# A change to a kernel

A Trainium2 kernel in raw Bass. Each change is traced through the code before it is run; then its result is given, and at the end why.

## The inputs

From the reference program:

~~~python
D_MODEL = 1024
BATCH = 1
SEQ = 256
DEPTH = 2
GRID_W = 64
CTX_LEN = 256
EPS = 1e-6
ROPE_THETA = 10000.0
F32 = jnp.float32
A_HEADS = 4
A_QK_DIM = 64
A_V_DIM = 2 * A_QK_DIM
A_WIDTH = A_HEADS * A_V_DIM
A_PROJ = 2 * (A_HEADS * 2 * A_QK_DIM) + A_WIDTH
Q_BLOCK = 128
B_HEADS = 8
B_HEAD = 64
B_WIDTH = B_HEADS * B_HEAD
B_DECAY_LORA = 64
B_AAA_LORA = 64
B_GATE_LORA = 128
B_GN_EPS = 64e-5
B_PROJ = 3 * B_WIDTH + B_DECAY_LORA + B_AAA_LORA + B_GATE_LORA
C_HEADS = 8
C_HEAD = 64
C_WIDTH = C_HEADS * C_HEAD
C_GROUPS = 2
C_REP = C_HEADS // C_GROUPS
C_STATE = 128
C_CONV = 5
C_CHUNK = 128
C_CONV_DIM = C_WIDTH + 2 * C_GROUPS * C_STATE
C_PROJ = C_WIDTH + C_CONV_DIM + 2 * C_HEADS
D_HEADS = 4
D_KEY = 64
D_VAL = 128
D_WIDTH = D_HEADS * D_VAL
D_GATE_LORA = 16
D_GATE_TAU = 16.0
D_CHUNK = 64
D_PROJ = 2 * D_HEADS * D_KEY + 2 * D_WIDTH + D_GATE_LORA
MLP_HIDDEN = 4 * D_MODEL
EVEN_IN = A_PROJ + B_PROJ
ODD_IN = C_PROJ + D_PROJ
MIX_WIDTH = A_WIDTH + B_WIDTH
def setup_inputs(seed=0):
    out = dict(first_inputs(seed))
    for name, value in second_inputs(seed + 1).items():
        if name != "x":
            out[name + "_2"] = value
    return out
def setup_inputs(seed=0):
    import zlib
    import numpy as np
    out = dict(_drawn_inputs(seed))
    spreads = {}
    factors = {'l0_norm1': 3.296,
     'l0_lam_q1': 4.634,
     'l0_lam_q2': 64.0,
     'l0_lam_k2': 4.171,
     'l0_subln': 10.654,
     'l0_w2_f': 8.0,
     'l0_w2_b': 8.0,
     'l0_a0': 8.0,
     'l0_k_k': 10.434,
     'l0_k_a': 3.922,
     'l0_lnx_w': 7.284,
     'l0_lnx_b': 43.844,
     'l1_conv_b': 6.772,
     'l1_d_skip': 200.0,
     'l1_ssm_norm': 28.752,
     'l1_gk_b_f': 8.0,
     'l1_gk_b_b': 8.0,
     'l1_gla_norm': 43.996,
     'sink_2': 8.0,
     'l0_norm2': 3.631,
     'l1_norm2': 5.185,
     'l1_dt_bias_f': 26.616,
     'l1_dt_bias_b': 29.624,
     'l1_a_log_b': 26.816,
     'l1_a_log_f': 8.0}
    for name, (base, spread) in spreads.items():
        noise = np.random.default_rng([zlib.crc32(name.encode()), seed]).standard_normal(out[name].shape)
        drawn = base * np.exp(spread * noise) if base else spread * noise
        out[name] = __import__('jax').numpy.asarray(drawn.astype(out[name].dtype))
    for name, factor in factors.items():
        out[name] = (out[name] * factor).astype(out[name].dtype)
    return out
~~~

## The kernel

This version passes the check below. Parts that the changes do not touch are left out, as marked.

~~~python
from contextlib import ExitStack
import numpy as np
import concourse.bass as bass
from concourse import mybir
F32 = mybir.dt.float32
F32R = mybir.dt.float32r
I32 = mybir.dt.int32
ALU = mybir.AluOpType
ACT = mybir.ActivationFunctionType
LOG_EXP = "natural_log_exp_and_others"
AX_X = mybir.AxisListType.X
P = 128
D = 1024
KT = D // P
LAT = 256
TOK = 512
CH = 128
NCH = TOK // CH
HID = 4096
FF = 2816
SLOTS = 4
SW = 256
# ... lines 23 to 62 left out
        low = (j // (2 * b) == i // (2 * b)) & ((j // b) % 2 == 1) & ((i // b) % 2 == 0)
        high = (j // (2 * b) == i // (2 * b)) & ((j // b) % 2 == 0) & ((i // b) % 2 == 1)
# ... lines 65 to 118 left out
ROWS = [
    [("c", 8), ("c_ctx", 8), ("l0_mod_b", 48), ("l0_norm1", 8), ("l0_norm2", 8), ("l0_mu", 14), ("l0_w0_f", 4),
     ("l0_w0_b", 4), ("l0_a0", 4), ("l0_k_k", 4), ("l0_k_a", 4), ("l0_r_k", 4), ("l0_lnx_w", 4), ("l0_lnx_b", 4),
     ("l0_subln", 1)],
    [("l1_mod_b", 48), ("l1_norm1", 8), ("l1_norm2", 8), ("l1_conv_w", 40), ("l1_conv_b", 8), ("l1_ssm_norm", 4),
     ("l1_gk_b_f", 2), ("l1_gk_b_b", 2), ("l1_gla_norm", 1)],
# ... lines 125 to 136 left out
        self.net, self.nc, self.name, self.sems = net, net.nc, name, []
    def sem(self, what):
        s = self.nc.alloc_semaphore(f"{self.name}_{what}")
        self.sems.append(s)
        return s
# ... lines 142 to 155 left out
        self.net.cleared = self.sems
class Chain:
    def __init__(self, engine, sem):
        self.engine, self.sem, self.n = engine, sem, 0
# ... lines 160 to 170 left out
    def __init__(self, loops, tail, slot, kts=(KT,) * SLOTS, depth=1):
        self.loops, self.tail, self.slot, self.kts, self.depth = loops, tail, slot, kts, depth
# ... lines 173 to 180 left out
    n, count = SLOTS * a.loops + a.tail, SLOTS * (a.loops + b.loops) + a.tail + b.tail
# ... lines 182 to 195 left out
        self.nc, self.ins, self.out, self.cleared = nc, ins, out, []
        self.log_exp_loaded = False
        self.places, self.at = {}, -(-nc.sbuf_base // 32) * 32
# ... lines 199 to 203 left out
        self.XT = sb("XT", [P, KT, TOK])
        self.HT = sb("HT", [P, KT, TOK])
# ... lines 206 to 223 left out
        self.SC = sb("SC", [P, 9240])
# ... lines 225 to 229 left out
        self.ps = [ctx.enter_context(nc.psum_tensor(f"bank{b}", [P, 512], F32)) for b in range(8)]
# ... lines 231 to 242 left out
    def low(self, s, kt, m):
        return self.RINGR[:, s, kt * SW + m * P:kt * SW + m * P + P]
    def ring_half(self, ring, s, m, kts):
        return ring[:, s, 0:kts * SW].rearrange("p (t m) -> p t m", m=SW)[:, :, m * P:m * P + P]
    def high(self, s, m):
        at = (2 * (s % 2) + m) * KT * P
        return self.SCR[:, at:at + KT * P].rearrange("p (t m) -> p t m", m=P)
# ... lines 250 to 258 left out
def feed(net, sp, w, used, following, straight=False):
# ... lines 260 to 279 left out
    def __init__(self, high, low, whole=None):
        self.high, self.low, self.whole = high, low, whole
# ... lines 282 to 284 left out
    high, low = net.high(s, m)[:, kt, :], net.low(s, kt, m)
# ... lines 286 to 289 left out
class Modulation:
    FIRST, ALL = 8, 48
    def __init__(self, net, ctx):
        self.net, self.nc = net, net.nc
        self.summed, self.copied, self.folded = (ctx.enter_context(net.nc.semaphore(f"mod_{what}"))
# ... lines 295 to 297 left out
        self.rows = net.SC[:, 8700:8956]
        self.sums = net.ps[7][:, 0:SW]
# ... lines 300 to 310 left out
    def add(self, pe, n, first):
        if n > first:
            self.fold(pe, n - 1, first)
        s = n % SLOTS
        pe.wait_ge(self.net.ring_loaded[s], 16 * (n // SLOTS + 1) + self.base[s])
        for i in range(2):
            for j in range(4):
                kt, group = 4 * i + j, slice(32 * j, 32 * j + 32)
                last = self.nc.tensor.matmul(self.sums[group, :], self.c[:, kt, :],
                                             self.net.RING[:, s, SW * kt:SW * kt + SW], start=(i == 0), stop=(i == 1))
        last.then_inc(self.summed, 1)
    def copy(self, act, n):
        act.wait_ge(self.summed, n + 1)
        if n:
            act.wait_ge(self.folded, n)
        act.activation(self.rows, self.sums, ACT.Copy).then_inc(self.copied, 1)
    def fold(self, pe, n, first):
        pe.wait_ge(self.copied, n + 1)
        for m in range(2):
            last = self.nc.tensor.matmul(self.columns[:, 2 * (n - first) + m, :], self.rows[:, P * m:P * m + P],
                                         self.net.const(C_FOLD, 2), start=True, stop=True)
        last.then_inc(self.folded, 1)
# ... lines 333 to 335 left out
        count, layer, of = 2 * (last + 1 - first), 2 * first // 48, 2 * (first - stage_first)
# ... lines 337 to 341 left out
        net, gain, at = self.net, COL[f"l{layer}_norm{half + 1}"], 48 * layer + 24 * half + 8
# ... lines 343 to 346 left out
    def __init__(self, net, st, name, w, x, before=None, parted=False, banks=8):
        self.net, self.w, self.x, self.before, self.parted, self.banks = net, w, x, before, parted, banks
        self.first_bank = (before.first_bank + before.tiles) % banks if before else 0
        self.high_ready, self.split_ready, self.used, self.taken = (
            st.sem(f"{name}_{what}") for what in ("high_ready", "split_ready", "used", "taken"))
# ... lines 352 to 357 left out
    def bank(self, q, m, tokens=None):
# ... lines 359 to 367 left out
    def high(self, act, q, m):
        net, s = self.net, q % SLOTS
        if m == 0:
            act.wait_ge(net.ring_loaded[s], 16 * (q // SLOTS + 1) + self.base[s])
        if q >= SLOTS:
            act.wait_ge(self.used, 2 * (q - SLOTS) + m + 1)
        elif self.before:
            last = self.before.total - 1 - (self.before.total - 1 - q) % SLOTS
            act.wait_ge(self.before.used, 2 * last + m + 1)
        act.activation(net.high4(s, m)[:, 0:self.w.kts[s], :], net.ring_half(net.RING, s, m, self.w.kts[s]),
                       ACT.Copy).then_inc(self.high_ready, 1)
    def low(self, dve, q, m):
        net, s = self.net, q % SLOTS
        whole, low = (net.ring_half(ring, s, m, self.w.kts[s]) for ring in (net.RING, net.RINGR))
        dve.wait_ge(self.high_ready, 2 * q + m + 1)
        net.nc.vector.tensor_tensor(low, whole, net.high4(s, m)[:, 0:self.w.kts[s], :].bitcast(F32),
                                    ALU.subtract).then_inc(self.split_ready, 1)
    def ready(self, pe, q, m):
        tile = self.tile(q, m)
        pe.wait_ge(self.split_ready, 2 * q + m + 1)
        if q % self.w.depth == 0:
            if tile >= self.banks:
                pe.wait_ge(self.taken, self.released(tile - self.banks))
            elif self.before:
                pe.wait_ge(self.before.taken, self.before.released(self.before.tiles - self.before.banks + tile))
    def passes(self, q, m, kt, tokens, start=None, stop=None):
        net, s, depth, bank = self.net, q % SLOTS, self.w.depth, self.bank(q, m, tokens)
        at = sum(self.w.kts[s - s % depth:s]) + kt
        start = at == 0 if start is None else start
        stop = q % depth == depth - 1 and kt == self.w.kts[s] - 1 if stop is None else stop
        high, low = net.high4(s, m)[:, kt, :], net.low(s, kt, m)
        x_high, x_low = self.x.high[:, at, tokens], self.x.low[:, at, tokens]
        net.nc.tensor.matmul(bank[:, tokens], high, x_high, start=start, stop=False)
        net.nc.tensor.matmul(bank[:, tokens], high, x_low, start=False, stop=False)
        return net.nc.tensor.matmul(bank[:, tokens], low, x_high, start=False, stop=stop)
    def half(self, pe, q, m, tokens, wait=None):
        self.ready(pe, q, m)
        for kt in range(self.w.kts[q % SLOTS]):
# ... lines 406 to 412 left out
        self.net, self.layer, self.half = net, layer, half
        name = f"lead{layer}{half}"
        self.lat_done, self.squared, self.summed, self.rstd_ready, self.scaled, self.high_ready, self.split_ready = (
            st.sem(f"{name}_{what}") for what in ("lat_done", "squared", "summed", "rstd_ready", "scaled",
                                                  "high_ready", "split_ready"))
        self.pool_own, self.act_own = st.sem(f"{name}_pool_own"), st.sem(f"{name}_act_own")
        self.sums, self.square = net.LORA[:, 0, :], net.LORA[:, 1, :]
        self.rstd, self.total = net.SC[:, 8192:8704], net.ps[6]
# ... lines 421 to 441 left out
        net, link = self.net, Chain(act, self.act_own)
# ... lines 443 to 452 left out
    def shift(self, t, j):
        return self.net.MOD[:, 48 * self.layer + 24 * self.half + t, j:j + 1]
    def scale(self, dve, t, j):
        net, tokens = self.net, self.TOKENS[j]
# ... lines 457 to 459 left out
    def low(self, dve, t, j):
        net, tokens = self.net, self.TOKENS[j]
        dve.wait_ge(self.high_ready, KT * j + t + 1)
        net.nc.vector.scalar_tensor_tensor(net.HR[:, t, tokens], net.HT[:, t, tokens], self.shift(t, j),
                                           net.OR[:, t, tokens].bitcast(F32), ALU.add,
                                           ALU.subtract).then_inc(self.split_ready, 1)
# ... lines 466 to 474 left out
def first_mlp_stage(net, w_out, w_ups, w_downs, w_in, in_order, in_widths):
    nc = net.nc
    HT, PT, OT = net.HT[:, :, :], net.PT[:, :, :], net.OT[:, :, :]
    HR, PR, OR = net.HR[:, :, :], net.PR[:, :, :], net.OR[:, :, :]
    normed = Operand(OR, HR)
    hidden = Operand(PR[:, 0:16, :], PR[:, 16:32, :], PT[:, 16:32, :])
    everything = slice(0, TOK)
    lats, rest = Lead.TOKENS
    with Stage(net, "first_mlp") as st:
# ... lines 484 to 573 left out
            def highs(n):
                if n < len(slots):
                    part, q = slots[n]
                    for m in range(2):
                        part.high(act, q, m)
# ... lines 579 to 603 left out
        def _(dve):
            link = Chain(dve, own)
            def lows(n):
                if n < len(slots):
                    part, q = slots[n]
                    for m in range(2):
                        part.low(dve, q, m)
# ... lines 611 to 669 left out
class OddInputs:
    def __init__(self, net, st, odd):
        self.net, self.odd, self.ssd, self.gla = net, odd, SsdMemory(net), GlaMemory(net)
# ... lines 673 to 678 left out
        split = net.PR[:, 28:30, :].rearrange("p t m -> p (t m)")
        self.high, self.low = (split[:, n:n + 384].rearrange("p (t m) -> p t m", m=48) for n in (0, 384))
# ... lines 681 to 688 left out
        self.sums = ([v.rearrange("p (s m) -> p s m", m=LAT) for v in whole] +
                     [net.PT[:, t:t + n, LAT:TOK] for t, n in ((20, 2), (22, 2), (10, 1), (11, 1))])
# ... lines 691 to 693 left out
        net, nc, ssd = self.net, self.net.nc, self.ssd
# ... lines 695 to 734 left out
        net, ssd = self.net, self.ssd
# ... lines 736 to 759 left out
        net, width = self.net, self.ssd.widths[t]
# ... lines 761 to 771 left out
    def lows(self, dve, link, d):
        low = self.gla.low
        for t in range(2):
            dve.wait_ge(self.gate_raw, 2 * d + t + 1)
            dve.wait_ge(self.gate_abs, 2 * d + t + 1)
            dve.tensor_scalar(low[:, t, :], self.gate_bank(t), self.bias(d, t), 0.0, ALU.add,
                              ALU.min).then_inc(self.gate_low, 1)
        dve.wait_ge(self.gate_low, 2 * d + 2)
    def sum_logs(self, dve, link, d):
        low, cum = self.gla.low, self.gla.cum[:, d]
# ... lines 782 to 791 left out
        net, ssd = self.net, self.ssd
# ... lines 793 to 838 left out
class Renewal:
    def __init__(self, net, st, name, y_gains, gains, y=None):
        self.net, self.y, self.y_gains, self.gains = net, y, y_gains, gains
# ... lines 842 to 846 left out
        self.sums, self.sums_2 = net.G2[:, 0:LAT], net.G2[:, LAT:2 * LAT]
# ... lines 848 to 869 left out
        nc.tensor.matmul(total, ones, self.sums, start=True, stop=False)
# ... lines 871 to 889 left out
        def low(t):
            dve.wait_ge(self.high_ready, t + 1)
            vector.scalar_tensor_tensor(self.net.HR[:, t, 0:LAT], x[t], self.gains[t],
                                        self.net.OR[:, t, 0:LAT].bitcast(F32), ALU.mult,
                                        ALU.subtract).then_inc(self.split_ready, 1)
# ... lines 895 to 907 left out
    def highs(self, act, between={}):
        for t in range(KT):
            act.wait_ge(self.renewed, t + 1)
            act.activation(self.net.OR[:, t, 0:LAT], self.x[t], ACT.Copy, scale=self.gains[t]).then_inc(self.high_ready, 1)
            act.activation(self.squares[t], self.x[t], ACT.Square).then_inc(self.x_squared, 1)
            if t in between:
                between[t]()
# ... lines 915 to 927 left out
class Recall:
    def __init__(self, net, st):
        self.net = net
        (self.rows_in, self.turned, self.copied, self.squared, self.summed_up, self.summed, self.root_ready) = (
            st.sem(f"memory_{what}") for what in ("rows_in", "turned", "copied", "squared", "summed_up", "summed",
                                                  "root_ready"))
        self.rows = net.XT[:, :, LAT:TOK]
        self.raw, self.sums = net.HT[:, :, LAT:TOK], net.G2[:, LAT:2 * LAT]
# ... lines 936 to 950 left out
    def copy(self, act, f):
        act.wait_ge(self.turned, f + 1)
        act.activation(self.raw[:, f, :], self.net.ps[6 + f % 2][:, 0:LAT], ACT.Copy).then_inc(self.copied, 1)
# ... lines 954 to 972 left out
        into = SecondMemory(self.net).memory_root
        act.wait_ge(self.summed, 1)
        link(act.activation(into, self.net.ps[7][:, 0:LAT], ACT.Ln, scale=1.0 / D, bias=self.net.eps(EPS)))
        act.activation(into, into, ACT.Exp, scale=-0.5).then_inc(self.root_ready, 1)
class RecallSplit:
    def __init__(self, net, st, layer):
        self.net, self.mem = net, SecondMemory(net)
        self.gains = [net.par("g_mem_2", KT * layer + t) for t in range(KT)]
        self.high_ready, self.split_ready = st.sem(f"memory{layer}_high_ready"), st.sem(f"memory{layer}_split_ready")
    def high(self, act, t):
        act.activation(self.net.XR[:, t, LAT:TOK], self.mem.memory[:, t, :], ACT.Copy,
                       scale=self.gains[t]).then_inc(self.high_ready, 1)
    def low(self, dve, t):
        dve.wait_ge(self.high_ready, t + 1)
        self.net.nc.vector.scalar_tensor_tensor(self.net.OR[:, t, LAT:TOK], self.mem.memory[:, t, :], self.gains[t],
                                                self.net.XR[:, t, LAT:TOK].bitcast(F32), ALU.mult,
                                                ALU.subtract).then_inc(self.split_ready, 1)
class SecondInput(Part):
# ... lines 991 to 995 left out
    def products(self, pe, renewal, recall_split):
        lats = slice(0, LAT)
        self.x = self.of_memory
        for q in range(2):
            for m in range(2):
                if q == 0 and m == 0:
                    self.ready(pe, q, m)
                    for kt in range(KT):
                        pe.wait_ge(recall_split.split_ready, 1 + kt)
                        step = self.passes(q, m, kt, lats)
                        if kt == 4:
                            renewal.sum_first(pe)
                    step.then_inc(self.used, 1)
                else:
                    self.half(pe, q, m, lats)
        self.x = self.of_x
        rows_side_by_side(pe, self, 2, renewal.split_ready, slots=1)
        for q in range(3, 7):
            for m in range(2):
                self.half(pe, q, m, lats)
                if q == 4 and m == 0:
                    renewal.sum_second(pe)
# ... lines 1018 to 1040 left out
class Runner:
    def __init__(self, run):
        self.slots = [(part, q) for part in run for q in range(part.total)]
    def highs(self, act, n):
        if n < len(self.slots):
            part, q = self.slots[n]
            for m in range(2):
                part.high(act, q, m)
    def lows(self, dve, n):
        if n < len(self.slots):
            part, q = self.slots[n]
            for m in range(2):
                part.low(dve, q, m)
def second_mlp_stage(net, w_out, w_up, w_down, w_in, following):
    nc, mem = net.nc, SecondMemory(net)
    HT, PT, OT = net.HT[:, :, :], net.PT[:, :, :], net.OT[:, :, :]
    HR, PR, OR, XR = net.HR[:, :, :], net.PR[:, :, :], net.OR[:, :, :], net.XR[:, :, :]
    lats, rest = slice(0, LAT), slice(LAT, TOK)
    gains = lambda name, layer: [net.par(name, KT * layer + t) for t in range(KT)]
    with Stage(net, "second_mlp") as st:
        mixed = Part(net, st, "out1", w_out, Operand(HR[:, :, lats], OR[:, :, lats], OT[:, :, lats]), banks=6)
        normed = Operand(OR[:, :, lats], HR[:, :, lats])
# ... lines 1063 to 1226 left out
class LatentLead:
# ... lines 1228 to 1263 left out
    def shift(self, t):
        return self.net.MOD[:, 48 * self.layer + 24 * self.half + t, 0:1]
    def highs(self, act, between={}):
        for t in range(KT):
            act.wait_ge(self.scaled, t + 1)
            act.activation(self.net.OR[:, t, 0:LAT], self.net.HT[:, t, 0:LAT], ACT.Identity,
                           bias=self.shift(t)).then_inc(self.high_ready, 1)
            if t in between:
                between[t]()
# ... lines 1273 to 1286 left out
class SecondMixers:
# ... lines 1288 to 1423 left out
    def on_act(self, act, between={}):
# ... lines 1425 to 1436 left out
        def copy(u):
            act.wait_ge(self.turned, u + 1)
            if u >= 4:
                act.wait_ge(self.out_ready, u // 2 - 1)
            act.activation(mem.prob_t[:, u % 4, :], self.turned_bank(u)[:, :], ACT.Copy).then_inc(self.copied_by_act, 1)
# ... lines 1442 to 1486 left out
    def on_dve(self, dve, link):
# ... lines 1488 to 1525 left out
        def copy(u):
            dve.wait_ge(self.turned, u + 1)
            if u >= 4:
                dve.wait_ge(self.out_ready, u // 2 - 1)
            nc.vector.tensor_copy(mem.prob_t[:, u % 4, :], self.turned_bank(u)[:, :]).then_inc(self.copied_by_dve, 1)
# ... lines 1531 to 1559 left out
def second_layer_stage(net, layer, w_out, w_ffn_in, w_ffn_out, w_in, following):
    nc, mem = net.nc, SecondMemory(net)
    PT, OT = net.PT[:, :, :], net.OT[:, :, :]
    HR, PR, OR, XR = net.HR[:, :, :], net.PR[:, :, :], net.OR[:, :, :], net.XR[:, :, :]
# ... lines 1564 to 1571 left out
    with Stage(net, f"second_layer{layer}") as st:
        out = Part(net, st, "out", w_out, Operand(HR[:, :, lats], OR[:, :, lats], OT[:, :, lats]), banks=6)
        normed = Operand(OR[:, :, lats], HR[:, :, lats])
# ... lines 1575 to 1592 left out
        turned, copied, stored = st.sem("turned"), [st.sem(f"copied{a}") for a in range(2)], st.sem("stored")
# ... lines 1594 to 1615 left out
        def _(pe):
# ... lines 1617 to 1648 left out
            else:
                fed.sum_first(pe)
                for t in range(KT):
# ... lines 1652 to 1654 left out
                    for a in range(2):
                        step = nc.tensor.transpose(net.ps[a + 2 * (t // 4)][:, P * (t % 4):P * (t % 4) + P],
                                                   net.XT[:, t, P * a:P * a + P], net.const(C_IDENT))
                        if t % 4 == 3:
                            step.then_inc(turned, 1)
        @st.scalar
        def _(act):
# ... lines 1662 to 1671 left out
            for n, t in enumerate(order):
                act.wait_ge(group_scaled, n + 1)
                act.activation(out.x.high[:, t], out.x.whole[:, t], ACT.Copy).then_inc(group_high, 1)
            for n, (part, q) in enumerate(runner.slots):
# ... lines 1676 to 1681 left out
                for m in range(2):
                    if part is out:
                        act.wait_ge(out.used, 2 * q + m + 1)
                        if out.tile(q, m) >= KT - 2:
                            mixed.square_last(act, m, out.bank(q, m)[:, lats])
                        act.activation(PT[:, 2 * q + m, lats], out.bank(q, m)[:, lats], ACT.Copy).then_inc(out.taken, 1)
# ... lines 1688 to 1693 left out
                    elif part is down and q % part.w.depth == part.w.depth - 1:
                        act.wait_ge(down.used, 2 * q + m + 1)
# ... lines 1696 to 1698 left out
                        act.activation(OT[:, tile, lats], down.bank(q, m)[:, lats], ACT.Copy).then_inc(down.taken, 1)
# ... lines 1700 to 1715 left out
            if last:
                for n in range(2):
                    act.wait_ge(turned, 2 * n + 2)
                    act.activation(rows[:, 1, 512 * n:512 * n + 512], net.ps[1 + 2 * n][:, :],
                                   ACT.Copy).then_inc(copied[1], 1)
        @st.vector
        def _(dve):
# ... lines 1723 to 1740 left out
            for n, (part, q) in enumerate(runner.slots):
# ... lines 1742 to 1745 left out
                for m in range(2):
                    if part is gates and q % 2 == 0:
                        dve.wait_ge(gates.used, 2 * q + m + 1)
# ... lines 1749 to 1752 left out
                    elif part is gates:
                        low, top, whole = (v[:, q - 1 + m, :] for v in (hidden.low, hidden.high, hidden.whole))
                        dve.wait_ge(gates.used, 2 * q + m + 1)
# ... lines 1756 to 1768 left out
                if n == at_in - 1:
                    fed.renew(dve, link, {} if last else {2: lambda: runner.lows(dve, at_in + 2)})
                    if not last:
                        for m in range(2):
                            inward.take(dve, 0, m, fed)
                        runner.lows(dve, at_in + 3)
            if last:
                for n in range(2):
                    dve.wait_ge(turned, 2 * n + 1)
                    nc.vector.tensor_copy(rows[:, 0, 512 * n:512 * n + 512], net.ps[2 * n][:, :]).then_inc(copied[0], 1)
def first_stage(net, mod, w_in):
    nc, ins, n_first = net.nc, net.ins, mod.FIRST
    rows = net.PT[:, 31, 0:3 * P].rearrange("p (g m) -> p g m", m=P)
# ... lines 1782 to 1787 stand in the diff
    HT, HR, OR = net.HT[:, :, :], net.HR[:, :, :], net.OR[:, :, :]
# ... lines 1789 to 1801 stand in the diff
        shifted_by_dve, shifted_by_act, high_ready, split_ready = (
            st.sem("shifted_by_dve"), st.sem("shifted_by_act"), st.sem("high_ready"), st.sem("split_ready"))
        lam_exp, lam_sums, own, act_own = st.sem("lam_exp"), st.sem("lam_sums"), st.sem("dve_own"), st.sem("act_own")
# ... lines 1805 to 1810 stand in the diff
            for n, name in enumerate(("x", "ctx")):
                for t in range(2):
                    sp.dma_start(tokens[:, 2 * n + t, :], ins[name][0, P * t:P * t + P, :]).then_inc(x_in[2 * n + t], 16)
            for k, n in enumerate(slots):
# ... lines 1815 to 1820 stand in the diff
            w1 = ins["l1_w_in"]
            for at, col in ((0, 1536), (16, 3088)):
                sp.dma_start(net.WDG[:, :, at:at + 16],
                             w1[:, col:col + 16].rearrange("(t k) m -> k t m", k=P)).then_inc(late_in, 16)
# ... lines 1825 to 1827 left out
        def _(pool):
            pool.memset(mod.c, 0.0).then_inc(zeroed, 1)
            pool.memset(net.WF[:, :, :, :], 0.0).then_inc(zeroed, 1)
            small = [(net.LORA[0:64, 0, :], ins["l0_w2_f"]), (net.LORA[0:64, 1, :], ins["l0_w2_b"]),
                     (net.LORA[64:128, 0, :], ins["l0_a2"]), (net.G2[:, :], ins["l0_g2"]),
                     (net.GUP[:, 0, :], ins["l1_gk_up_f"]), (net.GUP[:, 1, :], ins["l1_gk_up_b"])]
            for n, name in enumerate(("l1_dt_bias_f", "l1_dt_bias_b", "l1_a_log_f", "l1_a_log_b",
                                      "l1_d_skip")):
                small.append((net.HEADROW[:, 8 * n:8 * n + 8], ins[name].partition_broadcast(P)))
            small.append((net.SINKROW[:, :], ins["sink_2"].rearrange("a b -> (a b)").partition_broadcast(P)))
            for n, name in enumerate(("l0_lam_q1", "l0_lam_k1", "l0_lam_q2", "l0_lam_k2")):
                small.append((net.LAMROW[:, n, :], ins[name].partition_broadcast(P)))
            pool.wait_ge(zeroed, 2)
# ... lines 1841 to 1843 left out
            for layer in range(2):
                for g in range(4):
                    o = 64 * (g % 2)
                    pool.dma_start(net.WF[o:o + 64, layer, g // 2, o:o + 64],
                                   ins["w_fourier_2"][layer, g]).then_inc(smalls_in, 16)
            pool.wait_ge(smalls_in, 16 * (len(small) + 8))
        @st.tensor
        def _(pe):
            ident = net.const(C_IDENT)
            def add(k):
                pe.wait_ge(slot_in[k % 3], 16 * (k // 3 + 1))
                if k:
                    pe.wait_ge(mod.copied, k)
                for i in range(2):
                    for j in range(4):
                        kt, group = 4 * i + j, slice(32 * j, 32 * j + 32)
                        last = nc.tensor.matmul(mod.sums[group, :], mod.c[:, kt, :], landing[k % 3][:, SW * kt:SW * kt + SW],
                                                start=(i == 0), stop=(i == 1))
                last.then_inc(mod.summed, 1)
            def fold(k):
                pe.wait_ge(mod.copied, k + 1)
# ... lines 1865 to 1936 stand in the diff
                if q == 8:
                    pe.wait_ge(aff_ready, KT // 2)
                    pe.wait_ge(rows_in[1], 16 * n_late_rows)
                    turn_rows(1, net.ps[6])
                elif q == 9:
                    pe.wait_ge(cols_ready, 2)
                    turn_rows(2, net.ps[6])
        @st.scalar
        def _(act):
            link = Chain(act, act_own)
            def highs(q):
# ... lines 1948 to 1966 stand in the diff
                act.wait_ge(normed, t + 1)
                for j, at in parts:
                    h = HT[:, t, at:at + LAT]
                    act.activation(h, h, ACT.Identity, scale=net.AFF[:, 0, t, j:j + 1],
                                   bias=net.MOD[:, t, j:j + 1]).then_inc(shifted_by_act, 1)
                act.wait_ge(shifted_by_dve, p + 1)
# ... lines 1973 to 1982 stand in the diff
                act.activation(mod.c[:, :, n], net.ps[6][:, 8 * n:8 * n + 8], ACT.Silu).then_inc(c_ready, 1)
            net.log_exp_loaded = False
            load_log_exp(net, act)
            for t in range(NCH):
                act.wait_ge(x_in[t], 16)
# ... lines 1988 to 2012 stand in the diff
                for m in range(2):
                    act.wait_ge(part.used, 2 * q + m + 1)
                    act.activation(net.PT[:, 2 * q + m, :], part.bank(q, m)[:, :], ACT.Copy).then_inc(part.taken, 1)
# ... lines 2016 to 2019 left out
        def _(dve):
            link = Chain(dve, own)
            def lows(q):
                if q < part.total:
                    for m in range(2):
                        part.low(dve, q, m)
            def take_rows(g, bank):
                r = sum(count for _, count in ROWS[g])
                dve.wait_ge(rows_turned, g + 1)
                nc.vector.tensor_copy(net.PAR[:, P * g:P * g + r], bank[:, 0:r]).then_inc(cols_ready, 1)
            def modulate(p):
                dve.wait_ge(mod.folded, 2 * p + 2)
                b, n1 = COL["l0_mod_b"], COL["l0_norm1"] + 2 * p
                wide = lambda at: net.PAR[:, at:at + 2].unsqueeze(2).to_broadcast([P, 2, 2])
                nc.vector.tensor_tensor(net.MOD[:, 2 * p:2 * p + 2, :], sections[:, 4 * p:4 * p + 2, :], wide(b + 2 * p), ALU.add)
                link(nc.vector.tensor_tensor(net.MOD[:, 8 + 2 * p:10 + 2 * p, :], sections[:, 4 * p + 2:4 * p + 4, :],
                                             wide(b + 8 + 2 * p), ALU.add))
# ... lines 2037 to 2043 stand in the diff
                    h = HT[:, 2 * p, at:at + LAT]
# ... lines 2045 to 2070 stand in the diff
            nc.vector.tensor_scalar(net.DER[:, 14:28], mu, -1.0, 1.0, ALU.mult, ALU.add)
            k_a = net.PAR[:, COL["l0_k_a"]:COL["l0_k_a"] + 4]
            nc.vector.tensor_scalar(net.DER[:, 28:32], k_a, -1.0, 1.0, ALU.mult, ALU.add)
            nc.vector.tensor_scalar(net.DER[:, 32:33], net.par("l0_subln"), 1.0 - LAM_INIT, None, ALU.mult)
            for q in range(part.total):
                if q >= 2:
                    lows(q + 2)
# ... lines 2078 to 2091 left out
def diff_prepare_stage(net, mod):
    nc = net.nc
    values = net.SC[:, 0:2048].rearrange("p (t m) -> p t m", m=512)
    part = net.SC[:, 2048:2048 + 2 * LAT].rearrange("p (b m) -> p b m", m=LAT)
    with Stage(net, "diff_prepare") as st:
        rotated, added, turned, own = st.sem("rotated"), st.sem("added"), st.sem("turned"), st.sem("dve_own")
# ... lines 2098 to 2102 left out
        def _(pe):
# ... lines 2104 to 2108 left out
            for t in range(NCH):
# ... lines 2110 to 2112 left out
                last.then_inc(turned, 1)
        @st.scalar
        def _(act):
            for t in range(NCH):
                act.wait_ge(turned, t + 1)
# ... lines 2118 to 2129 left out
def diff_attention_stage(net, mod, first_slot, last_slot):
# ... lines 2131 to 2140 left out
    with Stage(net, "diff_attention") as st:
        scored, max_ready, exp_ready = st.sem("scored"), st.sem("max_ready"), st.sem("exp_ready")
        mixed_ready, turned, turned_copied = st.sem("mixed_ready"), st.sem("turned"), st.sem("turned_copied")
# ... lines 2144 to 2239 left out
        def _(dve):
# ... lines 2241 to 2248 left out
            def shift(t):
                f = net.PT[:, 12 + t, :]
                dve.wait_ge(damped, t + 1)
                nc.vector.scalar_tensor_tensor(f, near[t], net.DER[:, t:t + 1], f, ALU.mult, ALU.add)
# ... lines 2253 to 2293 left out
def group_norm_stage(net, name, groups, n, eps, adds=(), mod=None, slot=None):
    nc = net.nc
    with Stage(net, name) as st:
        squared, summed, rstd_ready = st.sem("squared"), st.sem("summed"), st.sem("rstd_ready")
# ... lines 2298 to 2402 left out
def rwkv_prepare_stage(net, mod, first_slot, last_slot):
# ... lines 2404 to 2407 left out
    square, norm = net.HT[:, 0:4, :], net.OT[:, 4:8, :]
    a_in, norm_in = ([net.ps[n][:, :] for n in banks] for banks in ((1, 2, 3, 1), (2, 3, 1, 6)))
    decay_in, turned_in = ([net.ps[n][:, :] for n in banks] for banks in ((4, 5, 6, 0), (4, 5, 0, 2)))
    with Stage(net, "rwkv_prepare") as st:
        own, act_own = st.sem("dve_own"), st.sem("act_own")
        tanh_ready, a_summed, a_ready = st.sem("tanh_ready"), st.sem("a_summed"), st.sem("a_ready")
        squared, normed, floor_ready, root_ready = (st.sem("squared"), st.sem("normed"), st.sem("floor_ready"),
# ... lines 2415 to 2417 left out
        turned = st.sem("turned")
# ... lines 2419 to 2589 left out
def rwkv_chunks_stage(net, d):
# ... lines 2591 to 2606 left out
    with Stage(net, f"rwkv_chunks{d}") as st:
# ... lines 2608 to 2617 left out
        def _(pe):
            def products(n, cp):
# ... lines 2620 to 2758 left out
        def _(dve):
# ... lines 2760 to 2781 left out
            for j, c in enumerate(chunks):
# ... lines 2783 to 2787 left out
                if j < 7:
# ... lines 2789 to 2791 left out
                    sums = net.ps[2][:, 0:256].rearrange("p (t m) -> p t m", t=4)
# ... lines 2793 to 2805 left out
def rwkv_finish_stage(net, mod, first_slot, last_slot, following):
# ... lines 2807 to 2811 left out
    rstd = net.PT[:, 8:12, :]
# ... lines 2813 to 2934 left out
def odd_scan_stage(net):
# ... lines 2936 to 2948 left out
    with Stage(net, "odd_scan") as st:
# ... lines 2950 to 2955 left out
        turned, tokens_ready = st.sem("turned"), st.sem("tokens_ready")
        shifted, exped, k_scaled = st.sem("shifted"), st.sem("exped"), st.sem("k_scaled")
        @st.tensor
        def _(pe):
# ... lines 2960 to 3007 left out
            def products(c):
                for g in range(2):
                    last = nc.tensor.matmul(net.ps[2 + c][:, P * g:P * g + P], net.PT[:, 8 + g, CH * c:CH * c + CH],
                                            net.PT[:, 10 + g, CH * c:CH * c + CH], start=True, stop=True)
                last.then_inc(cb_ready, 1)
# ... lines 3013 to 3140 left out
        def _(dve):
# ... lines 3142 to 3180 left out
            def shift_halves(d):
                cum, shift, mids = gla.cum[:, d], gla.shift[:, d], cross[d][1]
# ... lines 3183 to 3191 left out
            def shift_cross(d):
                cum, shift, edge = gla.cum[:, d], gla.shift[:, d], cross[d][2]
# ... lines 3194 to 3201 left out
            def shift_end(d):
                qh, cum, shift, end = cross[d][0][0], gla.cum[:, d], gla.shift[:, d], cross[d][3]
# ... lines 3204 to 3244 left out
def gla_scan_stage(net, following):
# ... lines 3246 to 3254 left out
    with Stage(net, "gla_scan") as st:
        att_raw, att_ready = st.sem("att_raw"), st.sem("att_ready")
        turned, ktok_ready, state_summed, state_ready = (st.sem("turned"), st.sem("ktok_ready"), st.sem("state_summed"),
# ... lines 3258 to 3468 left out
def program(nc, ins, out):
    with ExitStack() as ctx:
# ... lines 3471 to 3483 left out
        HT, HR, OR = net.HT[:, :, :], net.HR[:, :, :], net.OR[:, :, :]
# ... lines 3485 to 3517 left out
~~~

## The check

Each version is built for the chip and then run in the instruction-level simulator with its race detector on. The run must end, and the outputs must be finite and agree with the reference within bounds. A version can fail by a data race, a semaphore race, a deadlock, NaN or inf, wrong values, a read of memory that it has not written, or a refusal by the build. The simulator fills memory that was never written with NaN and refuses most reads of bytes that still belong to an earlier tile. The race detector takes semaphore waits and drains, with what follows from them, as order. Queue order serves between TensorE's matmuls and transposes, except in the row-tile case below; on another engine it does not order a compute instruction's write after an earlier compute instruction's read, whatever the distance. It also counts as data races, when nothing orders them, two engines on one PSUM bank and 32-partition quadrant, reads included; two matmuls from different row tiles of one tiling mode into one bank and quadrant; and two Pool instructions in which different Q7 cores both read or both write the same 16 partitions, the cores being counted from each operand's start partition. A wait on an engine's compute instruction covers its earlier compute instructions. Most reads of SBUF or PSUM bytes last written under another tensor's name are refused, padding included.

## Change 1, to the kernel above

~~~diff
--- before.py
+++ after.py
@@ -1782,6 +1782,7 @@
     tokens = net.PT[:, 0:2 * NCH, :].rearrange("p t m -> p (t m)").rearrange("p (t d) -> p t d", d=D)
     square, rstd = net.PT[:, 8:10, :].rearrange("p t m -> p (t m)"), net.PT[:, 30, :]
     sums, roots = net.SC[:, 8960:8964], net.SC[:, 8964:8968]
+    mod_rows = [mod.rows, net.SC[:, 8968:9224]]
     spread, sections = net.ps[6][:, :], net.ps[6][:, 0:4 * n_first].rearrange("p (k n) -> p k n", n=2)
     slots = [n for p in range(n_first // 2) for n in (p, n_first // 2 + p)]
     landing = [net.PT[:, 16 + 4 * n:20 + 4 * n, :].rearrange("p t m -> p (t m)") for n in range(3)]
@@ -1789,13 +1790,13 @@
     parts = ((0, 0), (1, LAT))
     everything = slice(0, TOK)
     by_pairs = 3
-    copy_order = [6, 7, 0, 1, 2, 3, 4, 5]
+    turn_order, copies_by_dve, copies_by_act = [7, 6, 0, 3, 1, 4, 2, 5], [7, 6, 0, 1, 2], [3, 4, 5]
     with Stage(net, "first") as st:
         const_in, c_in, late_in = st.sem("const_in"), st.sem("c_in"), st.sem("late_in")
         x_in, slot_in = [st.sem(f"x{t}_in") for t in range(NCH)], [st.sem(f"slot{n}_in") for n in range(3)]
         rows_in = [st.sem(f"rows{g}_in") for g in range(2)]
-        zeroed, c_turned, c_ready, turned, copied = (st.sem("zeroed"), st.sem("c_turned"), st.sem("c_ready"),
-                                                     st.sem("turned"), st.sem("copied"))
+        zeroed, c_turned, c_ready, turned = st.sem("zeroed"), st.sem("c_turned"), st.sem("c_ready"), st.sem("turned")
+        copied, copied_by_act = st.sem("copied"), st.sem("copied_by_act")
         rows_turned, cols_ready = st.sem("rows_turned"), st.sem("cols_ready")
         root_ready, root_spread, rstd_ready, normed, aff_ready = (st.sem("root_ready"), st.sem("root_spread"),
                                                                   st.sem("rstd_ready"), st.sem("normed"), st.sem("aff_ready"))
@@ -1805,6 +1806,17 @@
         smalls_in = net.smalls_in
         n_late_rows = sum(len(t) for t in ROWS[1:])
         part = Part(net, st, "in0", w_in, Operand(OR, HR), banks=6)
+        places = [(g, sum(c for _, c in tile[:n]), name, count)
+                  for g, tile in enumerate(ROWS) for n, (name, count) in enumerate(tile)]
+        n_now = len(ROWS[0])
+        def fetch_rows(queue, some):
+            for g, r, name, count in some:
+                a = ins[name]
+                if len(a.shape) == 2:
+                    a = a.rearrange("a b -> (a b)")
+                into = rows[r:r + count, g, :]
+                queue.dma_start(into, a.rearrange("(t p) -> t p", p=P)).then_inc(
+                    c_in if g == 0 and r < 16 else rows_in[min(g, 1)], 16)
         @st.sync
         def _(sp):
             sp.dma_start(net.CONST[:, 0:C_OVER], ins["const_1"][:, 0:C_OVER]).then_inc(const_in, 16)
@@ -1815,6 +1827,8 @@
                 if k >= 3:
                     sp.wait_ge(mod.summed, k - 2)
                 sp.dma_start(landing[k % 3].rearrange("p (t m) -> p t m", m=SW), mod.views[0][n]).then_inc(slot_in[k % 3], 16)
+                if k == 0:
+                    fetch_rows(sp, places[2:n_now])
                 if k % 2:
                     net.fetch(sp, w_in, 0, k // 2)
             sp.dma_start(net.CONST[:, C_OVER:N_CONST], ins["const_1"][:, C_OVER:N_CONST]).then_inc(late_in, 16)
@@ -1865,72 +1879,81 @@
                 if k % 2 == 0 and k:
                     pe.wait_ge(aff_ready, k // 2)
                 for m in range(2):
-                    last = nc.tensor.matmul(sections[:, 2 * k + m, :], mod.rows[:, P * m:P * m + P],
+                    last = nc.tensor.matmul(sections[:, 2 * k + m, :], mod_rows[k % 2][:, P * m:P * m + P],
                                             net.const(C_FOLD, 2), start=True, stop=True)
                 last.then_inc(mod.folded, 1)
             def turn_rows(g, bank):
                 r = sum(count for _, count in ROWS[g])
                 nc.tensor.transpose(bank[:, 0:r], rows[0:r, g, :], ident[0:r, 0:r]).then_inc(rows_turned, 1)
-            def products(q, kts):
-                for m in range(2):
-                    if kts[0] == 0:
-                        part.ready(pe, q, m)
-                    for kt in kts:
-                        pe.wait_ge(split_ready, kt + 1)
-                        step = part.passes(q, m, kt, everything)
-                    if kts[-1] == KT - 1:
-                        step.then_inc(part.used, 1)
+            def products(q, m, kts):
+                if kts[0] == 0:
+                    part.ready(pe, q, m)
+                for kt in kts:
+                    pe.wait_ge(split_ready, kt + 1)
+                    step = part.passes(q, m, kt, everything)
+                if kts[-1] == KT - 1:
+                    step.then_inc(part.used, 1)
             pe.wait_ge(const_in, 16)
             pe.wait_ge(c_in, 32)
             nc.tensor.transpose(net.ps[6][:, 0:16], rows[0:16, 0, :], ident[0:16, 0:16]).then_inc(c_turned, 1)
             for t in range(NCH):
                 pe.wait_ge(x_in[t], 16)
-                for f in range(KT):
+                for f in turn_order if t == NCH - 1 else range(KT):
                     if t == 0 and f == 6:
                         pe.wait_ge(c_ready, 2)
                     last = nc.tensor.transpose(net.ps[f][:, P * t:P * t + P], tokens[:, t, P * f:P * f + P], ident)
-                last.then_inc(turned, 1)
-            pe.wait_ge(c_ready, 2)
+                    if t == NCH - 1:
+                        last.then_inc(turned, 1)
             pe.wait_ge(copied, 2)
-            add(0)
             pe.wait_ge(root_ready, 1)
             for t in range(NCH):
                 last = nc.tensor.matmul(spread[:, P * t:P * t + P], roots[:, t:t + 1].to_broadcast([P, P]), ident,
                                         start=True, stop=True)
             last.then_inc(root_spread, 1)
+            add(0)
+            pe.wait_ge(rows_in[0], 16 * (len(ROWS[0]) - 2))
+            pe.wait_ge(copied_by_act, len(copies_by_act))
+            turn_rows(0, net.ps[5])
             add(1)
-            pe.wait_ge(rows_in[0], 16 * (len(ROWS[0]) - 2))
-            pe.wait_ge(copied, KT)
-            turn_rows(0, net.ps[5])
             pe.wait_ge(rstd_ready, 1)
             fold(0)
             fold(1)
-            products(0, (0, 1))
+            pe.wait_ge(copied, len(copies_by_dve))
+            products(0, 0, (0, 1))
             add(2)
+            products(0, 1, (0,))
+            add(3)
             fold(2)
-            add(3)
+            products(0, 1, (1,))
             fold(3)
+            products(1, 0, (0, 1))
+            products(1, 1, (0, 1))
+            products(0, 0, (2, 3))
+            products(0, 1, (2, 3))
+            add(4)
+            products(1, 0, (2, 3))
+            add(5)
+            fold(4)
+            products(1, 1, (2,))
+            fold(5)
+            products(1, 1, (3,))
             pe.wait_ge(cols_ready, 1)
-            products(0, (2, 3))
-            products(1, (0, 1))
-            add(4)
-            products(1, (2,))
-            fold(4)
-            add(5)
-            products(1, (3,))
-            fold(5)
-            products(0, (4, 5))
-            products(1, (4, 5))
-            products(2, (0, 1))
+            for kts in ((0, 1), (2, 3)):
+                for m in range(2):
+                    products(2, m, kts)
+            products(0, 0, (4, 5))
             add(6)
-            products(2, (2,))
+            products(0, 1, (4,))
+            add(7)
             fold(6)
-            add(7)
-            products(2, (3,))
+            products(0, 1, (5,))
             fold(7)
-            products(2, (4, 5))
+            for q in (1, 2):
+                for m in range(2):
+                    products(q, m, (4, 5))
             for q in range(by_pairs):
-                products(q, (6, 7))
+                for m in range(2):
+                    products(q, m, (6, 7))
             for q in range(by_pairs, part.total):
                 for m in range(2):
                     part.half(pe, q, m, everything)
@@ -1948,19 +1971,11 @@
                 if q < part.total:
                     for m in range(2):
                         part.high(act, q, m)
-            def fetch_rows(some):
-                for g, r, name, count in some:
-                    a = ins[name]
-                    if len(a.shape) == 2:
-                        a = a.rearrange("a b -> (a b)")
-                    into = rows[r:r + count, g, :]
-                    act.dma_start(into, a.rearrange("(t p) -> t p", p=P)).then_inc(
-                        c_in if g == 0 and r < 16 else rows_in[min(g, 1)], 16)
             def copy(k):
                 act.wait_ge(mod.summed, k + 1)
-                if k:
-                    act.wait_ge(mod.folded, k)
-                act.activation(mod.rows, mod.sums, ACT.Copy).then_inc(mod.copied, 1)
+                if k > 1:
+                    act.wait_ge(mod.folded, k - 1)
+                act.activation(mod_rows[k % 2], mod.sums, ACT.Copy).then_inc(mod.copied, 1)
             def operand(p):
                 act.wait_ge(aff_ready, p + 1)
                 t = 2 * p + 1
@@ -1973,10 +1988,7 @@
                 act.activation(OR[:, t - 1, :], HT[:, t - 1, :], ACT.Copy).then_inc(high_ready, 1)
                 act.wait_ge(shifted_by_act, 2 * p + 2)
                 act.activation(OR[:, t, :], HT[:, t, :], ACT.Copy).then_inc(high_ready, 1)
-            places = [(g, sum(c for _, c in tile[:n]), name, count)
-                      for g, tile in enumerate(ROWS) for n, (name, count) in enumerate(tile)]
-            n_now = len(ROWS[0])
-            fetch_rows(places[:n_now])
+            fetch_rows(act, places[:2])
             act.wait_ge(c_turned, 1)
             act.wait_ge(zeroed, 1)
             for n in range(2):
@@ -1988,25 +2000,31 @@
                 link(act.activation(square, tokens[:, t, :], ACT.Square, accum_out=sums[:, t:t + 1]))
             link(act.activation(roots, sums, ACT.Ln, scale=1.0 / D, bias=net.eps(EPS)))
             act.activation(roots, roots, ACT.Exp, scale=-0.5).then_inc(root_ready, 1)
-            copy(0)
+            for f in copies_by_act:
+                act.wait_ge(turned, turn_order.index(f) + 1)
+                act.activation(net.XT[:, f, :], net.ps[f][:, :], ACT.Copy).then_inc(copied_by_act, 1)
             act.wait_ge(root_spread, 1)
             act.activation(rstd, spread, ACT.Copy).then_inc(rstd_ready, 1)
+            copy(0)
             copy(1)
+            part.high(act, 0, 0)
             operand(0)
-            highs(0)
+            part.high(act, 0, 1)
             copy(2)
+            part.high(act, 1, 0)
             copy(3)
+            part.high(act, 1, 1)
             operand(1)
-            highs(1)
             copy(4)
+            part.high(act, 2, 0)
             copy(5)
+            part.high(act, 2, 1)
             operand(2)
-            highs(2)
             copy(6)
             copy(7)
             operand(3)
             highs(3)
-            fetch_rows(places[n_now:])
+            fetch_rows(act, places[n_now:])
             for q in range(part.total):
                 if q >= 2:
                     highs(q + 2)
@@ -2037,7 +2055,7 @@
                 nc.vector.scalar_tensor_tensor(net.AFF[:, 0, 2 * p:2 * p + 2, :], net.MOD[:, 8 + 2 * p:10 + 2 * p, :], 1.0,
                                                wide(n1), ALU.add, ALU.mult).then_inc(aff_ready, 1)
                 dve.wait_ge(aff_ready, p + 1)
-            def operand(p):
+            def shift(p):
                 modulate(p)
                 dve.wait_ge(normed, 2 * p + 1)
                 for j, at in parts:
@@ -2045,26 +2063,39 @@
                     step = nc.vector.tensor_scalar(h, h, net.AFF[:, 0, 2 * p, j:j + 1], net.MOD[:, 2 * p, j:j + 1],
                                                    ALU.mult, ALU.add)
                 step.then_inc(shifted_by_dve, 1)
+            def split(p):
                 for t in (2 * p, 2 * p + 1):
                     dve.wait_ge(high_ready, t + 1)
                     nc.vector.tensor_tensor(HR[:, t, :], HT[:, t, :], OR[:, t, :].bitcast(F32),
                                             ALU.subtract).then_inc(split_ready, 1)
-            dve.wait_ge(turned, NCH)
-            for f in copy_order:
+            def norm(t):
+                if t in copies_by_act:
+                    dve.wait_ge(copied_by_act, copies_by_act.index(t) + 1)
+                else:
+                    dve.wait_ge(copied, copies_by_dve.index(t) + 1)
+                nc.vector.tensor_tensor(HT[:, t, :], net.XT[:, t, :], rstd, ALU.mult).then_inc(normed, 1)
+            for f in copies_by_dve:
+                dve.wait_ge(turned, turn_order.index(f) + 1)
                 nc.vector.tensor_copy(net.XT[:, f, :], net.ps[f][:, :]).then_inc(copied, 1)
+            dve.wait_ge(rstd_ready, 1)
+            norm(0)
+            norm(1)
             take_rows(0, net.ps[5])
             dve.wait_ge(cols_ready, 1)
-            dve.wait_ge(copied, KT)
-            dve.wait_ge(rstd_ready, 1)
-            for t in range(KT):
-                nc.vector.tensor_tensor(HT[:, t, :], net.XT[:, t, :], rstd, ALU.mult).then_inc(normed, 1)
-            operand(0)
-            lows(0)
-            operand(1)
+            shift(0)
+            part.low(dve, 0, 0)
+            split(0)
+            part.low(dve, 0, 1)
+            for t in range(2, KT):
+                norm(t)
             lows(1)
-            operand(2)
+            shift(1)
+            split(1)
             lows(2)
-            operand(3)
+            shift(2)
+            split(2)
+            shift(3)
+            split(3)
             lows(3)
             mu = net.PAR[:, COL["l0_mu"]:COL["l0_mu"] + 14]
             nc.vector.tensor_scalar(net.DER[:, 0:14], mu, 0.5, None, ALU.mult)
~~~

### Trace

1. Hunks in order.
 - `mod_rows` adds SC columns 8968:9224 beside `mod.rows`.
 - `turn_order`, `copies_by_dve` and `copies_by_act` replace `copy_order`. The semaphore `copied_by_act` is new.
 - `places` and `fetch_rows(queue, some)` move up. SP now issues the 13 rows `places[2:15]` at k = 0.
 - PE: `fold` reads `mod_rows[k % 2]`, `products` takes one m, `turned` counts per bank at t = 3, and the whole sequence over banks 0–7 is reordered.
 - ACT: it copies banks 3, 4, 5 to XT, waits on `folded` one copy later, and splits the highs by m.
 - DVE: it copies five banks, and `operand` is split into `shift` and `split`. `norm` is spread out and the lows are interleaved.

2. Space. `sums` is 8960:8964, `roots` is 8964:8968, and the new rows run 8968:9224 inside SC's 9240. `mod.rows` is 8700:8956. None overlap. The body of `high4` is left out. Four slots of two 1024-column halves would fill 0:8192, which would stay clear. The first read of the second buffer is `fold(1)`, which waits `mod.copied` 2, and `copy(1)` writes the buffer.

3. Row DMAs. `places[:2]` are c (r=0) and c_ctx (r=8), both giving `c_in`, so PE's `c_in` 32 is met. The other 13 have r ≥ 16 and give `rows_in[0]`; ROWS[0] has 15 entries, so the wait is 16·13, exactly the full total. Late rows stay on ACT and use `rows_in[1]`. SP issues its rows at k = 0, before any wait on `mod.summed`, so PE's early wait for them cannot close a cycle. The total is the only value waited on.

4. Could a bank be read while PE writes it in the transposes? At t=3 the order 7,6,0,3,1,4,2,5 gives `turned` 1..8. DVE waits 1,2,3,5,7 for 7,6,0,1,2; ACT waits 4,6,8 for 3,4,5. Each wait covers the last write of its bank, and earlier token transposes precede it in the PE queue. ACT's earlier read of bank 6 for c is covered by PE's `c_ready` 2 at t=0, f=6. The removed second `c_ready` wait is implied by that one, so `mod.c` is also ready for `add(0)`.

5. Reuse of banks. PE waits `copied` 2 (banks 7 and 6 read), then writes spread into 6 and `add(0)` into 7. `turn_rows(0, ps[5])` waits `copied_by_act` 3, so banks 3, 4 and 5 are free. Products wait `copied` 5, so 0, 1 and 2 are free. `fold(0)` writes bank 6 after `rstd_ready` 1, ACT's read of spread. Tile 5 (q=2, m=1) uses bank 5 only after `cols_ready` 1, DVE's read. Tile 4 takes bank 4. All close on PE's printed waits.

6. Does double buffering lose a row block? `copy(2)` waits `folded` 1, meaning `fold(0)` has read buffer 0. `copy(3)` waits 2, `copy(7)` waits 6 (`fold(5)` has read buffer 1). The `mod.sums` bank is guarded separately: `add(k)` waits `mod.copied` k before rewriting bank 7, and `copy(k)` waits `summed` k+1. `fold(k)` waits `copied` k+1. For even k it also waits `aff_ready` k//2: `fold(2)` waits 1, after `modulate(0)` has read bank 6, and `fold(4)`, `fold(6)` wait 2 and 3. DVE reads only after `folded` 2p+2, with no later fold able to start before `aff_ready`. Closed. Eight copies and folds leave the final counters at 8 for later stages.

7. Start-up progress. ACT needs x, then `turned`, then `root_spread`. PE provides the spread after `copied` 2 and `root_ready`. ACT gives rstd and `copy(0)` on `summed` 1. PE then turns rows and runs `add(1)` on `mod.copied` 1. `copy(1)` waits `summed` 2 with no fold wait. `fold(0)` and `fold(1)` follow. DVE takes rstd, norms 0 and 1, takes rows, and enters `shift(0)` on `folded` 2.
 ACT `high(0,0)` precedes `operand(0)`, and `operand(0)` needs `normed` 2, `aff_ready` 1 and `shifted_by_dve` 1, all before any DVE wait on ACT's operand. DVE `low(0,0)` needs part `high_ready` 1; `split(0)` needs operand `high_ready` 1 and 2. PE `products(0,0,(0,1))` then goes.

8. Middle progress. `add(2)` waits `mod.copied` 2; `copy(2)` follows `high(0,1)`. PE `products(0,1,(0,))` waits part `split_ready` 2, given by `low(0,1)`. `add(3)` waits 3, from `copy(2)`; slot 0 wants 32, and SP's k=3 waited only `summed` 1. `fold(3)` wants `copied` 4; `copy(3)` comes after `high(1,0)`, whose ring fetch is at SP k=3, and needs `summed` 4, already given by `add(3)`.
 DVE `lows(1)` needs `high(1,1)`, after `copy(3)`. PE's q=1 products wait 3 and 4. `shift(1)` needs `folded` 4, given before those products, so kts 2 and 3 arrive. `add(4)` wants `copied` 4. `copy(4)` needs `summed` 5 after `operand(1)`; `add(5)` wants 5. `copy(5)` needs `high(2,0)` first: its ring fetch at k=5 needs only `summed` 3. `fold(5)` wants 6, met.

9. Last trips. `lows(2)` needs `high(2,1)`, after `copy(5)`. q=2 products wait part `split_ready` 5 and 6. `shift(2)` has `folded` 6, so kts 4 and 5 become ready. `add(6)` wants 6 and slot 0 at 48, with SP k=6 waiting `summed` 4. `copy(6)` follows `operand(2)`; `add(7)` wants 7, and `fold(7)` wants `copy(7)`. `split(3)` follows `folded` 8. PE needs no kt=6 before `fold(7)`. `highs(3)` uses the fetch at k=7, which waited `summed` 5. No cycle appears.

10. Could a split or norm read unfinished data? `norm(0,1,2)` waits `copied` 3,4,5; 6 and 7 wait 2 and 1; 3,4,5 wait `copied_by_act` 1,2,3. The order remains t = 0..7, so `normed` t+1 still names tile t. `shift(p)` waits `normed` 2p+1 before its in-place write. ACT touches the odd tile after `normed` 2p+2. `split(p)` reads the even tile through operand `high_ready`, which follows ACT's `shifted_by_dve` wait; the odd one follows `shifted_by_act`. Rstd is waited on once, before all norms.

11. Weights and sums. `low(0,0)` writes columns of half m=0 in slot 0 while `high(0,1)` may read half m=1: `ring_half` takes disjoint 128-column pieces of each 256. Part `high_ready` counts 1..6 in the order (0,0)…(2,1), matching `2q+m+1`. Each of banks 0–5 gets kts 0..7 in order, start only at kt=0, with no foreign matmul in that bank after its start. PSUM bits survive, since folds and adds use banks 6 and 7. The Trainium skill's PSUM page makes a start clear only its own bank's bits. `used` increments at kt 7 in order q, m, as ACT expects.

12. The riskiest accesses are the second row buffer, closed by `act.wait_ge(mod.folded, k - 1)`, and the bank 5 row transpose while ACT evacuates it, closed by `pe.wait_ge(copied_by_act, len(copies_by_act))`. ACT Copy keeps the fp32 values that DVE copied before. Every wait traced has an earlier producer. The residual doubt lies in left-out lines, such as `high4`'s placement. The forecast is a pass.

Verdict before the run: it passes the check (chance of passing: 90 in 100).

### Result

The version passed the check. It also gave the right result on a Trainium2 chip.

## Why change 1 passed

A near version failed with a data race:

~~~text
PsumBankConflict: PSUM bank conflict (core 0): PE WRITE(bank7) and the earlier Activation READ(bank7) both use PSUM bank 7, partitions 0-31, and nothing orders them: the earlier instruction is Activation instruction #15 and engine PE is only synchronized with Activation instructions through #10.
Prior Instruction I-1081 : ACT Activation wait:S[mod_summed]>=1 out=[dt.float32@SC_69_set+8700:[[9240, 128], [1, 256]]] in=[dt.float32@bank7_set:[[512, 128], [1, 256]], 0, 1, 0] func=ActivationFunctionType.Copy  update:S[mod_copied]++1
[cut]
~~~

From that version to this one:

~~~diff
--- before.py
+++ after.py
@@ -1783,5 +1783,4 @@
     square, rstd = net.PT[:, 8:10, :].rearrange("p t m -> p (t m)"), net.PT[:, 30, :]
     sums, roots = net.SC[:, 8960:8964], net.SC[:, 8964:8968]
-    mod_sums = [net.ps[7][:, 0:SW], net.ps[7][:, SW:2 * SW]]
     mod_rows = [mod.rows, net.SC[:, 8968:9224]]
     spread, sections = net.ps[6][:, :], net.ps[6][:, 0:4 * n_first].rearrange("p (k n) -> p k n", n=2)
@@ -1868,10 +1867,10 @@
             def add(k):
                 pe.wait_ge(slot_in[k % 3], 16 * (k // 3 + 1))
-                if k > 1:
-                    pe.wait_ge(mod.copied, k - 1)
+                if k:
+                    pe.wait_ge(mod.copied, k)
                 for i in range(2):
                     for j in range(4):
                         kt, group = 4 * i + j, slice(32 * j, 32 * j + 32)
-                        last = nc.tensor.matmul(mod_sums[k % 2][group, :], mod.c[:, kt, :], landing[k % 3][:, SW * kt:SW * kt + SW],
+                        last = nc.tensor.matmul(mod.sums[group, :], mod.c[:, kt, :], landing[k % 3][:, SW * kt:SW * kt + SW],
                                                 start=(i == 0), stop=(i == 1))
                 last.then_inc(mod.summed, 1)
@@ -1913,8 +1912,8 @@
             last.then_inc(root_spread, 1)
             add(0)
-            add(1)
             pe.wait_ge(rows_in[0], 16 * (len(ROWS[0]) - 2))
             pe.wait_ge(copied_by_act, len(copies_by_act))
             turn_rows(0, net.ps[5])
+            add(1)
             pe.wait_ge(rstd_ready, 1)
             fold(0)
@@ -1977,5 +1976,5 @@
                 if k > 1:
                     act.wait_ge(mod.folded, k - 1)
-                act.activation(mod_rows[k % 2], mod_sums[k % 2], ACT.Copy).then_inc(mod.copied, 1)
+                act.activation(mod_rows[k % 2], mod.sums, ACT.Copy).then_inc(mod.copied, 1)
             def operand(p):
                 act.wait_ge(aff_ready, p + 1)
~~~

The easiest break is PSUM bank 7. PE fills `mod.sums` there in `add(k)` and ACT reads it in `copy(k)`. The change gives the evacuated rows two buffers, `mod_rows[k % 2]`, and relaxes the ACT wait to `act.wait_ge(mod.folded, k - 1)`. It leaves the sums single. `add` keeps `pe.wait_ge(mod.copied, k)`, so no matmul enters bank 7 before `copy(k - 1)` has read it.

The near version split bank 7 into two halves and waited only `if k > 1`, on `k - 1`. `add(1)` then had no wait on `copy(0)`. In the message, I-1081 waits `S[mod_summed]>=1` and writes `SC_69_set+8700`, so it is `copy(0)`. It is ACT #15, and PE was synchronized only through #10. The PE instruction is cut from the message; it is likely a matmul of `add(1)`, writing the other half.

Disjoint columns do not help. The check and the Trainium skill's PSUM page both count bank and 32-partition quadrant, and that page reports the collision as a chip error. The near version on a chip: not run.

The relaxed row wait holds because `copy(k)` reuses the buffer that `fold(k - 2)` read, and `folded` at k - 1 covers it.

The trace in hindsight. The forecast was right. Step 6 decided it: it separates the row buffers from the bank and closes bank 7 with "`add(k)` waits `mod.copied` k before rewriting bank 7", the wait that the near version weakened.

The recount agrees: 13 early rows, `turned` values 1, 2, 3, 5, 7 and 4, 6, 8, and `slot_in` targets 32 and 48. 

Step 12 ranked the row buffer and bank 5 as riskiest and did not list bank 7 there, although the near run shows that it was the place one edit from failing.

Step 2 rested on the left-out body of `high4`; the pass settles that doubt for this program. Steps 7 to 9 traced progress without finding a cycle, and the run ended.

To carry over. When a PE to ACT hand-off is double-buffered, check the SBUF copy and the PSUM source separately. Two column halves of one bank, in the same 32-partition quadrants, still need PE's next write to wait for ACT's read of the other half.
